# A change to a kernel

A Trainium2 kernel in raw Bass. Each change is traced through the code before it is run; then its result is given, and at the end why.

## The inputs

From the reference program:

~~~python
D_MODEL = 1024
BATCH = 1
SEQ = 256
DEPTH = 1
D_RNN = D_MODEL
N_RNN_BLOCKS = 8
RNN_BLOCK = D_RNN // N_RNN_BLOCKS
RNN_CONV_W = 4
LRU_C = 8.0
D_CONF = D_MODEL
CONF_CONV_W = 31
N_GROUPS = 4
EXPERTS_PER_GROUP = 8
N_EXPERTS = N_GROUPS * EXPERTS_PER_GROUP
TOP_K_IN_GROUP = 2
D_EXPERT = 256
RMS_EPS = 1e-6
LN_EPS = 1e-5
SPLITS = (D_RNN, 2 * D_RNN, 2 * D_RNN + D_CONF, 2 * D_RNN + 2 * D_CONF,
          2 * D_RNN + 2 * D_CONF + D_MODEL)
D_IN_PROJ = 2 * D_RNN + 2 * D_CONF + 2 * D_MODEL
kernel_name = "hawk_conformer_hmoe_block"
_drawn_inputs = setup_inputs
def setup_inputs(seed: int = 0) -> dict:
    key = jax.random.key(seed)
    ks = jax.random.split(key, 24)
    f32 = jnp.float32
    L = DEPTH
    def nrm(k, shape, scale):
        return jax.random.normal(k, shape, f32) * scale
    a0 = jax.random.uniform(ks[6], (L, D_RNN), f32, 0.9, 0.999)
    return {
        "x": jax.random.normal(ks[0], (BATCH, SEQ, D_MODEL), f32),
        "g_mix": 1.0 + nrm(ks[1], (L, D_MODEL), 0.01),
        "w_in": nrm(ks[2], (L, D_MODEL, D_IN_PROJ), D_MODEL ** -0.5),
        "rnn_conv_w": nrm(ks[3], (L, RNN_CONV_W, D_RNN), RNN_CONV_W ** -0.5),
        "rnn_conv_b": nrm(ks[4], (L, D_RNN), 0.01),
        "lru_w_r": nrm(ks[5], (L, N_RNN_BLOCKS, RNN_BLOCK, RNN_BLOCK), RNN_BLOCK ** -0.5),
        "lru_b_r": nrm(ks[7], (L, N_RNN_BLOCKS, RNN_BLOCK), 0.01),
        "lru_w_i": nrm(ks[8], (L, N_RNN_BLOCKS, RNN_BLOCK, RNN_BLOCK), RNN_BLOCK ** -0.5),
        "lru_b_i": nrm(ks[9], (L, N_RNN_BLOCKS, RNN_BLOCK), 0.01),
        "lru_a_param": jnp.log(a0) - jnp.log1p(-a0),
        "w_rnn_out": nrm(ks[10], (L, D_RNN, D_MODEL), D_RNN ** -0.5),
        "conf_conv_w": nrm(ks[11], (L, CONF_CONV_W, D_CONF), CONF_CONV_W ** -0.5),
        "conf_conv_b": nrm(ks[12], (L, D_CONF), 0.01),
        "conf_ln_g": 1.0 + nrm(ks[13], (L, D_CONF), 0.01),
        "conf_ln_b": nrm(ks[14], (L, D_CONF), 0.01),
        "w_conf_out": nrm(ks[15], (L, D_CONF, D_MODEL), D_CONF ** -0.5),
        "w_out": nrm(ks[16], (L, D_MODEL, D_MODEL), D_MODEL ** -0.5),
        "g_ffn": 1.0 + nrm(ks[17], (L, D_MODEL), 0.01),
        "w_group_router": nrm(ks[18], (L, D_MODEL, N_GROUPS), D_MODEL ** -0.5),
        "b_group_router": nrm(ks[19], (L, N_GROUPS), 0.01),
        "w_expert_router": nrm(ks[20], (L, D_MODEL, N_EXPERTS), D_MODEL ** -0.5),
        "b_expert_router": nrm(ks[21], (L, N_EXPERTS), 0.01),
        "w_gate": nrm(ks[22], (L, N_EXPERTS, D_MODEL, D_EXPERT), D_MODEL ** -0.5),
        "w_up": nrm(ks[23], (L, N_EXPERTS, D_MODEL, D_EXPERT), D_MODEL ** -0.5),
        "w_down": nrm(jax.random.fold_in(key, 99), (L, N_EXPERTS, D_EXPERT, D_MODEL), D_EXPERT ** -0.5),
        "g_final": 1.0 + nrm(jax.random.fold_in(key, 100), (D_MODEL,), 0.01),
    }
def setup_inputs(seed=0):
    import zlib
    import numpy as np
    out = dict(_drawn_inputs(seed))
    spreads = {}
    factors = {'g_mix': 12.03,
     'rnn_conv_b': 8.801,
     'lru_b_r': 36.98,
     'lru_b_i': 29.551,
     'conf_ln_g': 200.0,
     'conf_ln_b': 200.0,
     'b_group_router': 21.568,
     'b_expert_router': 64.0,
     'g_final': 181.31,
     'conf_conv_b': 8.0,
     'g_ffn': 8.0}
    for name, (base, spread) in spreads.items():
        noise = np.random.default_rng([zlib.crc32(name.encode()), seed]).standard_normal(out[name].shape)
        drawn = base * np.exp(spread * noise) if base else spread * noise
        out[name] = __import__('jax').numpy.asarray(drawn.astype(out[name].dtype))
    for name, factor in factors.items():
        out[name] = (out[name] * factor).astype(out[name].dtype)
    return out
~~~

## The kernel

This version passes the check below. Parts that the changes do not touch are left out, as marked.

~~~python
from contextlib import ExitStack
import concourse.bass as bass
from concourse import mybir
F32 = mybir.dt.float32
F32R = mybir.dt.float32r
BF16 = mybir.dt.bfloat16
I32 = mybir.dt.int32
ALU = mybir.AluOpType
ACT = mybir.ActivationFunctionType
ENG = mybir.EngineType
AX = mybir.AxisListType.X
P = 128
T = 256
TC = T // P
D = 1024
KC = D // P
CONVW = 31
RNNW = 4
LRU_C = 8.0
RMS_EPS = 1e-6
LN_EPS = 1e-5
NG = 4
NE = 32
PER_GROUP = NE // NG
FE = 256
FC = FE // P
SLOTS = 64
QUAD = 4
NQ = NE // QUAD
PANEL = 2048
PN = PANEL // KC
SEG = D // PN
NMIX = 9 * SEG
UNITS = 6
RING = 8
SPAN = 4
SPAN_UNITS = SPAN * UNITS
EXTRA = 20
LOW = 6
K_RNN, K_GELU, K_GA, K_GB, K_YA, K_YB, K_WOUT = (n * SEG for n in range(2, 9))
SPLIT = [1, 2, 3] + list(range(K_GA, NMIX))
HI_SLOT, MIX_SLOT = SEG, 2 * SEG
R_GMIX, R_RCB, R_RCW, R_BR, R_BI, R_A, R_CCB, R_LNG, R_LNB, R_GFFN, R_CCW = 0, 1, 2, 6, 7, 8, 9, 10, 11, 12, 13
NROW = R_CCW + CONVW
def bcast(ap, axis, n):
    shape = list(ap.shape)
    shape[axis] = n
    return ap.broadcast_to(shape)
def build(nc, x, g_mix, w_in, rnn_conv_w, rnn_conv_b, lru_w_r, lru_b_r, lru_w_i, lru_b_i, lru_a_param,
# ... lines 50 to 54 left out
    def sb(name, shape, dt=F32, where=None):
        return (where or stack).enter_context(nc.sbuf_tensor(name, shape, dt))
    def loop(engine, lo, hi):
        return nc.Fori(lo, hi, engines=(engine,), hint_back_edge=True)
    def sem(name):
        return stack.enter_context(nc.semaphore(name))
    with stack:
# ... lines 62 to 65 left out
            hres = sb("hres", [P, TC, D], F32, alias)
            actT = sb("actT", [P, KC, T], F32, alias)
        extra = sb("extra", [P, 2, PANEL])
        par = sb("par", [P, KC, NROW])
        ident = sb("ident", [P, P])
        ones = sb("ones", [P, P])
# ... lines 72 to 75 left out
        stat = sb("stat", [P, 20])
# ... lines 77 to 84 left out
        u_hi = sb("u_hi", [P, KC, T], F32R, mixer_mem)
        u_lo = sb("u_lo", [P, KC, T], F32R, mixer_mem)
        MIXER = [("bufG", 0), ("cpad", CONVW - 1), ("bufC", 0), ("bufA", RNNW - 1), ("gateA", 0),
# ... lines 88 to 91 left out
        bufG_r, cpad_r, bufC_r, bufA_r, gateA_r, _, _, _ = (
            sb(name + "_r", [P, KC, T + pad], F32R, mixer_mem) for name, pad in MIXER)
        vecs = bufB[0:NROW, 0:4, :].rearrange("p a b -> p (a b)")
        rdiag = bufD[:, 0, :].rearrange("p (t a) -> p t a", t=TC)
        lruw = gateB[:, :, :].rearrange("p (w a) (h j) -> p w (a h) j", w=2, h=2)
        lsc = sb("lsc", [P, 8, KC], F32, mixer_mem)
        cacc = sb("cacc", [P, 2, T], F32, mixer_mem)
        lnw = sb("lnw", [P, 3, T], F32, mixer_mem)
# ... lines 100 to 122 left out
        ps = stack.enter_context(nc.psum_tensor("ps", [P, 8, 512], F32))
        x_in = [sem(f"x_in{tc}") for tc in range(TC)]
        vec_in = sem("vec_in")
# ... lines 126 to 133 left out
        gp_step = sem("gp_step")
        dve_step = sem("dve_step")
        act_step = sem("act_step")
        dve_rdiag = sem("dve_rdiag")
        pe_rstd = sem("pe_rstd")
        dve_rstd = sem("dve_rstd")
        dve_u = sem("dve_u")
        pe_par = sem("pe_par")
        par_ready = sem("par_ready")
        act_ssq = sem("act_ssq")
        dve_var = sem("dve_var")
        act_std = sem("act_std")
        act_whi = sem("act_whi")
        dve_wlo = sem("dve_wlo")
        act_split = sem("act_split")
        dve_split = sem("dve_split")
# ... lines 150 to 154 left out
        pe_chunk = sem("pe_chunk")
        act_evac = sem("act_evac")
# ... lines 157 to 212 left out
        def rows_by_chunk(w):
            return w.rearrange("(k p) n -> p k n", p=P)
        win_v = rows_by_chunk(w_in[0])
        tail_v = [rows_by_chunk(w[0]) for w in (w_rnn_out, w_conf_out, w_out)]
        SEG_RNN, SEG_GELU, SEG_CVAL, SEG_CGATE, SEG_GA, SEG_GB = range(6)
        C_HALVES = (slice(0, KC // 2), slice(KC // 2, KC))
        def unit(u):
            return ring[:, 2 * u:2 * u + 2, :] if u < LOW else ring_high[:, 2 * (u - LOW):2 * (u - LOW) + 2, :]
        def slot_kn(t, s):
            return t[:, s, :].rearrange("p (k n) -> p k n", k=KC)
        param_rows = [(R_GMIX, g_mix), (R_CCW, conf_conv_w[0]), (R_RCW, rnn_conv_w[0]), (R_RCB, rnn_conv_b),
                      (R_CCB, conf_conv_b), (R_GFFN, g_ffn),
                      (R_BR, lru_b_r.rearrange("l h j -> l (h j)")),
                      (R_BI, lru_b_i.rearrange("l h j -> l (h j)")), (R_A, lru_a_param),
                      (R_LNG, conf_ln_g), (R_LNB, conf_ln_b)]
        block = stack.enter_context(nc.Block())
        @block.sync
        def _(sp):
            for tc in range(TC):
                sp.dma_start(hres[:, tc, :], x_v[:, tc, :]).then_inc(x_in[tc], 16)
            for r, v in param_rows[:5]:
                sp.dma_start(vecs[r:r + v.shape[0], :], v).then_inc(vec_in, 16)
            def load_unit(g, n):
                pair, part = n % UNITS // 3, n % 3
                dst, full = (extra[:, :, :], extra_full) if n == EXTRA else (unit(n % RING), ex_full[n % RING])
                for j in range(2):
                    e = g % NQ * QUAD + (2 * pair + j)
                    for h in range(2):
                        if part < 2:
                            src = (w_gate, w_up)[h][0, bass.ds(e, 1), :, :].rearrange("a (k p) n -> p (a k) n", p=P)
                            src = src[:, part * KC // 2:(part + 1) * KC // 2, :]
                            d = dst.rearrange("p a (k n) -> p (a k) n", n=4 * FE)[:, :, (2 * j + h) * FE:(2 * j + h + 1) * FE]
                        else:
                            src = w_down[0, bass.ds(e, 1), :, :].rearrange("a (f p) n -> p (a f) n", p=P)[:, h, :]
                            d = dst[:, j, h * D:(h + 1) * D]
                        sp.dma_start(d, src).then_inc(full, 16)
            def place_free(first, n):
                if n % SPAN_UNITS == (EXTRA + RING) % SPAN_UNITS:
                    return
                before = n - (SPAN_UNITS if n == EXTRA else RING)
                g, pair, part = first + before // UNITS, before % UNITS // 3, before % 3
                if part < 2:
                    sp.wait_ge((pe_gu_half, pe_gu)[part], g * 2 + (pair + 1))
                else:
                    sp.wait_ge(pe_down, g * 2 + (pair + 2))
            order = [(seg, p) for p in range(SEG) for seg in (SEG_CVAL, SEG_CGATE)]
            order += [(seg, p) for seg in (SEG_RNN, SEG_GELU, SEG_GA, SEG_GB, 6, 7, 8) for p in range(SEG)]
            for k in range(NMIX):
                if k >= SEG:
                    sp.wait_ge(pe_chunk, KC + 2 * (k - SEG + 1))
                seg, p = order[k]
                if seg < 6:
                    src = win_v[:, :, seg * D + p * PN: seg * D + (p + 1) * PN]
                else:
                    src = tail_v[seg - 6][:, :, p * PN:(p + 1) * PN]
                sp.dma_start(slot_kn(ring, MIX_SLOT + k % SEG), src).then_inc(mixw_full[k % SEG], 16)
                if k in (K_RNN, K_RNN + SEG // 2):
                    load_unit(0, (k - K_RNN) // 2)
                if k == K_YB + 1:
                    load_unit(LOW // UNITS, LOW)
            sp.wait_ge(pe_chunk, KC + 8 * KC)
            sp.wait_ge(dve_yb, 1)
            sp.dma_start(gffn[:, :], bcast(g_ffn, 0, P)).then_inc(gains_in, 16)
            sp.dma_start(gfin[:, :], bcast(g_final.rearrange("(a d) -> a d", a=1), 0, P)).then_inc(gains_in, 16)
            load_unit((LOW + 1) // UNITS, LOW + 1)
            for p in (1, 3):
                sp.wait_ge(pe_wout, 2 * (p + 1))
                for s in (HI_SLOT + p, MIX_SLOT + p):
                    load_unit(0, s // 2)
            sp.wait_ge(pe_h_in, 1)
            load_unit(EXTRA // UNITS, EXTRA)
            sp.wait_ge(dve_rankT, 1)
            for q in range(NQ):
                sp.dma_start(rank_q[:, q, :], rankT[q * QUAD:(q + 1) * QUAD, :]).then_inc(rankq_in, 16)
            for n in range(RING, SPAN_UNITS):
                if n != EXTRA:
# ... lines 289 to 303 left out
        def _(gp):
            n = [0]
            def link(ins):
                n[0] += 1
                ins.then_inc(gp_step, 1)
                gp.wait_ge(gp_step, n[0])
            link(gp.memset(ident[:, :], 0.0))
            link(gp.memset(ones[:, :], 1.0))
            link(gp.affine_select(out=ident[:, :], in_=ident[:, :], compare_op=ALU.not_equal, fill=1.0, base=0,
                                  pattern=[[-1, P]], channel_multiplier=1))
            link(gp.memset(ones_b[:, :], 1.0))
            link(gp.affine_select(out=tri_b[:, :], in_=ones_b[:, :], compare_op=ALU.is_gt, fill=0.0, base=0,
                                  pattern=[[1, P]], channel_multiplier=-1))
            link(gp.memset(bufA[:, :, 0:RNNW - 1], 0.0))
            link(gp.memset(cpad[:, :, 0:CONVW - 1], 0.0))
            link(gp.iota(iota_s[:, :], pattern=[[1, SLOTS]], base=1, channel_multiplier=0,
                         allow_small_or_imprecise_dtypes=True))
            link(gp.iota(desc[:, :], pattern=[[-1, NE]], base=NE, channel_multiplier=0,
                         allow_small_or_imprecise_dtypes=True))
            for half in (slice(0, SLOTS), slice(SLOTS, P)):
                link(gp.iota(slot_no[half, :], pattern=[[0, 1]], base=1, channel_multiplier=1,
                             allow_small_or_imprecise_dtypes=True))
            link(gp.tensor_scalar(selT[:, :, :].rearrange("p a (b t) -> p (a b) t", b=TC),
                                  bcast(ones[:, :].rearrange("p (a t) -> p a t", a=1), 1, 2 * TC),
                                  0.0, None, ALU.mult))
            gp.memset(wslot[:, :], 0.0).then_inc(dve_ws, 1)
            gp.wait_ge(dve_ws, 1)
            link(gp.memset(pair_row[:, :, :], 0.0))
            link(gp.affine_select(out=pair_row[:, :, :].rearrange("q a (b s) -> q (a b) s", b=2),
                                  in_=pair_row[:, :, :].rearrange("q a (b s) -> q (a b) s", b=2),
                                  compare_op=ALU.not_equal, fill=1.0, base=0,
                                  pattern=[[-1, QUAD], [0, SLOTS]], channel_multiplier=1))
            gp.wait_ge(mixw_full[SEG - 1], 16)
            gp.dma_start(lruw[:, 0, :, :], lru_w_r[0].rearrange("h i j -> i h j")).then_inc(lruw_in, 16)
            gp.dma_start(lruw[:, 1, :, :], lru_w_i[0].rearrange("h i j -> i h j")).then_inc(lruw_in, 16)
            gp.dma_start(wrt[:, :, 0:NG], rows_by_chunk(w_group_router[0])).then_inc(router_in, 16)
            gp.dma_start(wrt[:, :, NG:], rows_by_chunk(w_expert_router[0])).then_inc(router_in, 16)
            gp.dma_start(brt[:, 0:NG], bcast(b_group_router, 0, P)).then_inc(router_in, 16)
            gp.dma_start(brt[:, NG:], bcast(b_expert_router, 0, P)).then_inc(router_in, 16)
        @block.scalar
        def _(act):
            for r, v in param_rows[5:]:
                act.dma_start(vecs[r:r + v.shape[0], :], v).then_inc(vec_in, 16)
            def ready(func, n):
                act.activation(stat[:, 16 + n:17 + n], ones[:, 0:1], func)
            act.wait_ge(gp_step, 2)
            ready(ACT.Sqrt, 0)
            for tc in range(TC):
                act.wait_ge(x_in[tc], 16)
                act.activation(gateA[:, 4 * tc:4 * tc + 4, :].rearrange("p a b -> p (a b)"), hres[:, tc, :], ACT.Square,
                               accum_out=stat[:, tc:tc + 1]).then_inc(act_ssq, 1)
            act.wait_ge(dve_var, 1)
            act.activation(stat[:, 4:6], stat[:, 2:4], ACT.Sqrt).then_inc(act_std, 1)
            act.wait_ge(pe_chunk, KC)
            act.wait_ge(par_ready, 1)
            for c in range(KC):
                act.activation(actT[:, c, :], ps[:, c % 4, c // 4 * T:(c // 4 + 1) * T], ACT.Copy,
                               scale=par[:, c, R_GMIX:R_GMIX + 1]).then_inc(act_evac, 1)
            def take_conformer(i):
                for b in range(4):
                    act.wait_ge(pe_chunk, i * 4 + (KC + b + 1))
                    c = bass.ds(i * 2 + b % 2, 1)
                    d = cpad[:, c, CONVW - 1:] if b < 2 else gateA[:, c, :]
                    act.activation(d.rearrange("p a b -> p (a b)"), ps[:, b, 0:T],
                                   ACT.Copy if b < 2 else ACT.Sigmoid).then_inc(act_evac, 1)
            def weight_hi(k):
                act.wait_ge(mixw_full[k % SEG], 16 * (k // SEG + 1))
                act.activation(ring_r[:, HI_SLOT + k % SEG, :], ring[:, MIX_SLOT + k % SEG, :], ACT.Copy
                               ).then_inc(act_whi, 1)
            def take_panel(k, func, dst, before=None):
                for m in (2 * k, 2 * k + 1):
                    c = m % KC
                    act.wait_ge(pe_chunk, KC + m + 1)
                    if before:
                        before(c)
                    act.activation(dst[:, c, 0:T], ps[:, m % 4, 0:T], func).then_inc(act_evac, 1)
            def take_ga(p):
                take_panel(K_GA + p, ACT.Sigmoid, gateA, before=lambda c: act.wait_ge(dve_cmul, c + 1))
            def take_gb(p):
                take_panel(K_GB + p, ACT.Sigmoid, gateB)
            def take_ya(p):
                take_panel(K_YA + p, ACT.Copy, bufD)
            act.wait_ge(dve_u, KC)
            act.activation(u_hi[:, :, :], actT[:, :, :], ACT.Copy).then_inc(act_split, 1)
            for k in SPLIT[:3]:
                weight_hi(k)
            act.wait_ge(dve_labs, 1)
            act.activation(lsc[:, 1, :], lsc[:, 0, :], ACT.Exp, scale=-1.0).then_inc(act_lexp, 1)
            ready(ACT.Sigmoid, 3)
            def first_taps(i):
                act.wait_ge(dve_cmul, i * 2 + 2)
                for c in (2 * i, 2 * i + 1):
                    act.activation(bufC[:, c, :], cpad[:, c, 0:T], ACT.Identity, scale=par[:, c, R_CCW:R_CCW + 1],
                                   bias=par[:, c, R_CCB:R_CCB + 1]).then_inc(act_ctap, 1)
            def take_rnn(i):
                for b in range(4):
                    c = i * 4 + b
                    act.wait_ge(pe_chunk, 3 * KC + c + 1)
                    act.activation(bufA[:, c, RNNW - 1:], ps[:, b, 0:T], ACT.Copy).then_inc(act_evac, 1)
                    act.wait_ge(act_evac, 3 * KC + c + 1)
                    act.activation(bufB[:, c, :], bufA[:, c, 0:T], ACT.Identity, scale=par[:, c, R_RCW:R_RCW + 1],
                                   bias=par[:, c, R_RCB:R_RCB + 1]).then_inc(act_tap, 1)
            act.wait_ge(gp_step, 7)
            take_conformer(0)
            first_taps(0)
# ... lines 409 to 477 left out
            for p in range(SEG):
                weight_hi(K_YB + 2 + p)
                for c in (2 * p, 2 * p + 1):
                    act.wait_ge(dve_yb, 2 * c + 2)
                    act.activation(bufA_r[:, c, 0:T], gateA[:, c, :], ACT.Copy).then_inc(act_split, 1)
            weight_hi(K_WOUT + 2)
            weight_hi(K_WOUT + 3)
            def squares(p):
                for tc in range(TC):
                    act.wait_ge(dve_h, 2 * p + tc + 1)
                    act.activation(gateB[:, 2 * p + tc, :], hres[:, tc, p * PN:(p + 1) * PN], ACT.Square,
                                   accum_out=ssp[:, tc, p:p + 1]).then_inc(act_ssq, 1)
            def take_hT(p):
                for c in (2 * p, 2 * p + 1):
                    act.wait_ge(pe_hT, c + 1)
                    act.activation(actT[:, c, :], ps[:, c % 2, 0:T], ACT.Copy).then_inc(act_hT, 1)
            ready(ACT.Sqrt, 1)
            for p in range(SEG):
                squares(p)
                if p:
                    take_hT(p - 1)
            act.wait_ge(dve_var, 2)
            act.activation(stat[:, 4:6], stat[:, 2:4], ACT.Sqrt).then_inc(act_std, 1)
            take_hT(SEG - 1)
            act.wait_ge(dve_rstd2, 1)
# ... lines 503 to 513 left out
            def weighted_hi(pair, downs, weights):
                act.wait_ge(pe_down, downs)
                act.wait_ge(dve_ws, weights)
                act.activation(y_hi[:, :], ps[:, 6:8, :].rearrange("p a b -> p (a b)"), ACT.Copy,
                               scale=wslot[:, pair:pair + 1]).then_inc(act_yhi, 1)
            act.wait_ge(dve_rankT, 1)
            with loop(ENG.Activation, 0, n_rounds * NQ) as g:
# ... lines 521 to 542 left out
            for tc in range(TC):
# ... lines 544 to 546 left out
                act.wait_ge(dve_fin, 2 * tc + 1)
                act.activation(stat[:, 4 + tc:5 + tc], stat[:, 2 + tc:3 + tc], ACT.Sqrt).then_inc(act_fstd, 1)
        @block.vector
        def _(v):
            n = [0]
            def step(ins):
                n[0] += 1
                ins.then_inc(dve_step, 1)
                return n[0]
            def link(ins):
                v.wait_ge(dve_step, step(ins))
            def weight_lo(k):
                v.wait_ge(act_whi, SPLIT.index(k) + 1)
                v.tensor_tensor(ring_r[:, MIX_SLOT + k % SEG, :], ring[:, MIX_SLOT + k % SEG, :],
                                ring_r[:, HI_SLOT + k % SEG, :].bitcast(F32), ALU.subtract).then_inc(dve_wlo, 1)
            def operand_lo(count, lo, full, hi):
                v.wait_ge(act_split, count)
                v.tensor_tensor(lo, full, hi.bitcast(F32), ALU.subtract).then_inc(dve_split, 1)
            v.wait_ge(act_ssq, TC)
            v.tensor_scalar(stat[:, 2:4], stat[:, 0:2], 1.0 / D, RMS_EPS, ALU.mult, ALU.add
                            ).then_inc(dve_var, 1)
            v.wait_ge(pe_par, 1)
            v.tensor_copy(par[:, :, :].rearrange("p k r -> p (k r)"), ps[:, 7, 0:KC * NROW]).then_inc(par_ready, 1)
            v.wait_ge(act_std, 1)
            link(v.reciprocal(stat[:, 6:8], stat[:, 4:6]))
            v.wait_ge(gp_step, 3)
            for tc in range(TC):
                v.tensor_scalar(rdiag[:, tc, :], ident[:, :], stat[:, 6 + tc:7 + tc], None, ALU.mult
                                ).then_inc(dve_rdiag, 1)
            v.wait_ge(pe_rstd, 1)
            v.tensor_copy(lnw[:, 2, :], ps[:, 6, 0:T]).then_inc(dve_rstd, 1)
            v.wait_ge(dve_rstd, 1)
            for c in range(KC):
                v.wait_ge(act_evac, c + 1)
                v.tensor_tensor(actT[:, c, :], actT[:, c, :], lnw[:, 2, :], ALU.mult).then_inc(dve_u, 1)
            v.wait_ge(par_ready, 1)
            a_par = par[:, :, R_A:R_A + 1].rearrange("p k r -> p (k r)")
            link(v.tensor_scalar(lsc[:, 2, :], a_par, -1.0, None, ALU.mult))
            v.tensor_tensor(lsc[:, 0, :], lsc[:, 2, :], a_par, ALU.max).then_inc(dve_labs, 1)
            v.wait_ge(dve_u, KC)
            operand_lo(1, u_lo[:, :, :], actT[:, :, :], u_hi[:, :, :])
            for k in SPLIT[:3]:
                weight_lo(k)
            v.wait_ge(act_lexp, 1)
# ... lines 591 to 601 left out
            v.scalar_tensor_tensor(out=lsc[:, 7, :], in0=lsc[:, 6, :], scalar=-2.0 * LRU_C,
                                   in1=lsc[:, 3, :], op0=ALU.mult, op1=ALU.add).then_inc(dve_lsc, 1)
            def conv(lo, hi, src, acc, dst, taps, w_row, b_row, before, done, between={}, first=0, start=None):
                per = 2 * (taps - 1 - first)
                base = n[0] - lo * per
# ... lines 607 to 626 left out
            def gated(i):
                v.wait_ge(act_evac, i * 4 + (KC + 4))
                for j in range(2):
                    cc = bass.ds(i * 2 + j, 1)
                    c = cpad[:, cc, CONVW - 1:].rearrange("p a b -> p (a b)")
                    v.tensor_tensor(c, c, gateA[:, cc, :].rearrange("p a b -> p (a b)"), ALU.mult
                                    ).then_inc(dve_cmul, 1)
            def conformer_conv(lo, hi, before, **how):
                conv(lo, hi, cpad, lambda c, j: cacc[:, j:j + 1, :], lambda c, j: cpad[:, c, CONVW - 1:],
                     CONVW, R_CCW, R_CCB, before, dve_conv, **how)
# ... lines 637 to 641 left out
            def tap_and_sums(i):
                v.wait_ge(act_ctap, i * 2 + 2)
                v.wait_ge(dve_conv, i * 2)
# ... lines 645 to 649 left out
            def input_and_sums(i):
                v.wait_ge(dve_cmul, KC)
                v.wait_ge(dve_conv, KC - 2)
# ... lines 653 to 702 left out
            for p in range(SEG):
                for tc in range(TC):
                    v.wait_ge(pe_wout, 2 * p + tc + 1)
                    hcol = hres[:, tc, p * PN:(p + 1) * PN]
                    v.tensor_tensor(hcol, hcol, ps[:, 4 + tc, 0:PN], ALU.add).then_inc(dve_h, 1)
                if p == 0:
                    weight_lo(K_WOUT + 3)
# ... lines 710 to 715 left out
                for tc in range(TC):
                    v.wait_ge(dve_h, 2 * p + tc + 1)
                    cols = slice(p * PN, (p + 1) * PN)
                    v.tensor_tensor(hg[:, tc, cols], hres[:, tc, cols], gffn[:, cols], ALU.mult).then_inc(dve_hg, 1)
            v.wait_ge(act_ssq, TC + 2 * SEG)
            link(v.tensor_reduce(stat[:, 0:2], ssp[:, :, :], AX, ALU.add))
            v.tensor_scalar(stat[:, 2:4], stat[:, 0:2], 1.0 / D, RMS_EPS, ALU.mult, ALU.add).then_inc(dve_var, 1)
            v.wait_ge(act_std, 2)
            v.reciprocal(stat[:, 6:8], stat[:, 4:6]).then_inc(dve_rstd2, 1)
            v.wait_ge(dve_rstd2, 1)
            def hn_low(tc, half):
                cols = slice(half * D // 2, (half + 1) * D // 2)
                v.wait_ge(act_hn, tc + 1)
                v.scalar_tensor_tensor(out=hn_lo[:, tc, cols], in0=hg[:, tc, cols], scalar=stat[:, 6 + tc:7 + tc],
                                       in1=hn_hi[:, tc, cols].bitcast(F32), op0=ALU.mult, op1=ALU.subtract
                                       ).then_inc(dve_hn, 1)
            def col(k):
                return stat[:, k:k + TC].rearrange("p (t a) -> p t a", a=1)
# ... lines 734 to 741 left out
            def first_of(dst, src, top, width, tmp):
                link(v.tensor_tensor(rt[:, tmp, :, 0:width], src, bcast(top, 2, width), ALU.is_equal))
                d = bcast(desc[:, 0:width].rearrange("p (a w) -> p a w", a=1), 1, TC)
                link(v.tensor_tensor(rt[:, tmp, :, 0:width], rt[:, tmp, :, 0:width], d, ALU.mult))
                link(v.tensor_reduce(stat[:, 14:16], rt[:, tmp, :, 0:width], AX, ALU.max))
                link(v.tensor_tensor(dst, rt[:, tmp, :, 0:width], bcast(col(14), 2, width), ALU.is_equal))
# ... lines 748 to 774 left out
            def fill_sel(q):
                for tc in range(TC):
                    ins = v.tensor_tensor(
                        sel[:, tc, :].rearrange("p (e s) -> p e s", s=SLOTS),
                        bcast(rank[:, tc, q].rearrange("p (e a) -> p e a", a=1), 2, SLOTS),
                        bcast(iota_s[:, :].rearrange("p (a s) -> p a s", a=1), 1, QUAD), ALU.is_equal)
                return ins
# ... lines 782 to 813 left out
            def weighted_lo(pair, yhis):
                v.wait_ge(act_yhi, yhis)
                v.scalar_tensor_tensor(out=y_lo[:, :], in0=ps[:, 6:8, :].rearrange("p a b -> p (a b)"),
                                       scalar=wslot[:, pair:pair + 1], in1=y_hi[:, :].bitcast(F32),
                                       op0=ALU.mult, op1=ALU.subtract).then_inc(dve_ylo, 1)
# ... lines 819 to 850 left out
            for tc in range(TC):
# ... lines 852 to 854 left out
                v.wait_ge(act_fstd, tc + 1)
                v.reciprocal(stat[:, 6 + tc:7 + tc], stat[:, 4 + tc:5 + tc]).then_inc(dve_fin, 1)
                v.wait_ge(dve_fin, 2 * tc + 2)
                for half in range(2):
# ... lines 859 to 861 left out
                                           op0=ALU.mult, op1=ALU.mult).then_inc(dve_out, 1)
        @block.tensor
        def _(pe):
            def keep_warm(n):
                for _ in range(n):
                    pe.matmul(ps[:, 5, 0:P], ones[:, :], ones[:, :], start=True, stop=True)
            pe.wait_ge(gp_step, 3)
            keep_warm(7)
            for tc in range(TC):
                pe.wait_ge(x_in[tc], 16)
                for c in range(KC):
                    last = pe.transpose(ps[:, c % 4, c // 4 * T + tc * P:c // 4 * T + (tc + 1) * P],
                                        hres[:, tc, c * P:(c + 1) * P], ident[:, :])
            last.then_inc(pe_chunk, KC)
            pe.wait_ge(vec_in, 16 * 11)
            for c in range(KC):
                last = pe.transpose(ps[:, 7, c * NROW:(c + 1) * NROW], vecs[:, c * P:(c + 1) * P],
                                    ident[0:NROW, 0:NROW])
            last.then_inc(pe_par, 1)
            keep_warm(6)
            for tc in range(TC):
                pe.wait_ge(dve_rdiag, tc + 1)
                last = pe.matmul(ps[:, 6, tc * P:(tc + 1) * P], ones[:, :], rdiag[:, tc, :], start=True, stop=True)
            last.then_inc(pe_rstd, 1)
            keep_warm(7)
            def whole_panel(s, p, first=False):
                pe.wait_ge(mixw_full[p], s * 16 + 16)
                w = slot_kn(ring, MIX_SLOT + p)
                for m in (2 * p, 2 * p + 1):
                    pe.wait_ge(act_evac, s * KC + max(KC + m - 3, KC))
                    for k in range(KC):
                        if first:
                            pe.wait_ge(dve_u, k + 1)
                        last = pe.matmul(ps[:, m % 4, 0:T], w[:, k, (m % 2) * P:(m % 2 + 1) * P],
                                         actT[:, k, :], start=(k == 0), stop=(k == KC - 1))
                    last.then_inc(pe_chunk, 1)
            def split_products(dst, w_hi, w_lo, x_hi, x_lo, before=None):
                for k in range(KC):
                    if before:
                        before(k)
                    pe.matmul(dst, w_hi(k), x_hi(k), start=(k == 0), stop=False)
                    pe.matmul(dst, w_hi(k), x_lo(k), start=False, stop=False)
                    last = pe.matmul(dst, w_lo(k), x_hi(k), start=False, stop=(k == KC - 1))
                return last
            def split_panel(k, x_hi, x_lo, before):
                pe.wait_ge(dve_wlo, SPLIT.index(k) + 1)
                w_hi, w_lo = slot_kn(ring_r, HI_SLOT + k % SEG), slot_kn(ring_r, MIX_SLOT + k % SEG)
                for m in (2 * k, 2 * k + 1):
                    before(m)
                    cols = slice((m % 2) * P, (m % 2 + 1) * P)
                    split_products(ps[:, m % 4, 0:T], lambda c: w_hi[:, c, cols], lambda c: w_lo[:, c, cols],
                                   lambda c: x_hi[:, c, 0:T], lambda c: x_lo[:, c, 0:T]).then_inc(pe_chunk, 1)
            def evac_bank(m):
                pe.wait_ge(act_evac, KC + max(m - 3, 0))
            whole_panel(0, 0, first=True)
            pe.wait_ge(dve_split, 1)
            for k in SPLIT[:3]:
                split_panel(k, u_hi, u_lo, evac_bank)
            with loop(ENG.PE, 1, K_GA // SEG) as s:
                for p in range(SEG):
                    whole_panel(s, p)
            def recurrence_gates():
                pe.wait_ge(lruw_in, 32)
                for m in range(2 * KC):
                    c, w = m // 2, m % 2
                    if w == 0:
                        pe.wait_ge(dve_conv4, c + 1)
                    if m >= 4:
                        pe.wait_ge(act_lru, m - 3)
                    pe.matmul(ps[:, 4 + m % 4, 0:T], lruw[:, w, c, :], bufB[:, c, :], start=True, stop=True
                              ).then_inc(pe_lru, 1)
            def channel_sums(src, bank):
                for c in range(KC):
                    last = pe.matmul(ps[:, bank, 0:T], ones[:, :], src[:, c, :], start=(c == 0), stop=(c == KC - 1))
                last.then_inc(pe_sum, 1)
# ... lines 937 to 943 left out
                if k == K_YA - 1:
                    pe.wait_ge(act_sq, 1)
                    channel_sums(bufB, 5)
            pe.wait_ge(dve_split, 2)
            for k in range(K_YA, K_YB):
                split_panel(k, bufA_r, bufG_r, evac_bank)
            pe.wait_ge(dve_split, 4)
            def yb_bank(m):
                m -= 2 * K_YB
                if m < 4:
                    pe.wait_ge(act_evac, 8 * KC + m - 3)
                else:
                    pe.wait_ge(dve_yb, 2 * (m - 3) - 1)
            for k in range(K_YB, K_WOUT):
                split_panel(k, cpad_r, bufC_r, yb_bank)
            def h_transposes(p):
                for c in (2 * p, 2 * p + 1):
                    if c >= 2:
                        pe.wait_ge(act_hT, c - 1)
                    for tc in range(TC):
                        pe.wait_ge(dve_h, 2 * p + tc + 1)
                        last = pe.transpose(ps[:, c % 2, tc * P:(tc + 1) * P], hres[:, tc, c * P:(c + 1) * P],
                                            ident[:, :])
                    last.then_inc(pe_hT, 1)
            def logits(p):
                for c in (2 * p, 2 * p + 1):
                    pe.wait_ge(act_hT, c + 1)
                    for tc in range(TC):
                        last = pe.matmul(ps[:, 2 + tc, 0:NG + NE], actT[:, c, tc * P:(tc + 1) * P], wrt[:, c, :],
                                         start=(c == 0), stop=(c == KC - 1))
                return last
            for p in range(SEG):
                pe.wait_ge(dve_wlo, SPLIT.index(K_WOUT + p) + 1)
                w_hi, w_lo = slot_kn(ring_r, HI_SLOT + p), slot_kn(ring_r, MIX_SLOT + p)
                for tc in range(TC):
                    if p:
                        pe.wait_ge(dve_h, 2 * (p - 1) + tc + 1)
                    tok = slice(tc * P, (tc + 1) * P)
                    split_products(ps[:, 4 + tc, 0:PN], lambda k: bufA_r[:, k, tok], lambda k: gateA_r[:, k, tok],
                                   lambda k: w_hi[:, k, :], lambda k: w_lo[:, k, :],
                                   before=(lambda k: pe.wait_ge(dve_split, 4 + k + 1)) if p == tc == 0 else None
                                   ).then_inc(pe_wout, 1)
                if p >= 1:
                    h_transposes(p - 1)
# ... lines 988 to 993 left out
            logits(SEG - 1).then_inc(pe_logit, 1)
            pe.wait_ge(gp_step, 14)
            for b in (6, 7):
                last = pe.matmul(ps[:, b, :], selT[:, 0, 0:P], selT[:, :, :].rearrange("p a t -> p (a t)"),
# ... lines 998 to 1020 left out
            def scatter(pair, y, halves=(0, 1), stop=False):
                for nn in halves:
                    for tc in range(TC):
                        last = pe.matmul(ps[:, 2 * tc + nn, :], selT[:, pair, tc * P:(tc + 1) * P],
                                         y[:, nn * 512:(nn + 1) * 512], start=False, stop=stop,
                                         skip_group_check=True)
                last.then_inc(pe_scat, 1)
# ... lines 1028 to 1033 left out
                def wait_unit(n):
                    n += u * UNITS
                    if n == EXTRA:
                        pe.wait_ge(extra_full, i * 64 + 64)
                        return extra
                    loads = SPAN_UNITS // RING - (n % RING == EXTRA % RING)
                    pe.wait_ge(ex_full[n % RING], i * (64 * loads) + 64 * (n // RING + 1))
                    return unit(n % RING)
# ... lines 1042 to 1112 left out
_INS = ["x", "g_mix", "w_in", "rnn_conv_w", "rnn_conv_b", "lru_w_r", "lru_b_r", "lru_w_i", "lru_b_i",
# ... lines 1114 to 1116 left out
def kernel(**inputs):
# ... lines 1118 to 1122 left out
    for name in _INS:
        a = np.ascontiguousarray(inputs[name])
        arrays[f"in_{name}"] = a
        args.append(nc.dram_tensor(f"in_{name}", a.shape, mybir.dt.from_np(a.dtype), kind="ExternalInput").ap())
    shape = inputs["x"].shape
    out = nc.dram_tensor("out", shape, F32, kind="ExternalOutput").ap()
# ... lines 1129 to 1132 left out
~~~

## The check

Each version is built for the chip and then run in the instruction-level simulator with its race detector on. The run must end, and the outputs must be finite and agree with the reference within bounds. A version can fail by a data race, a semaphore race, a deadlock, NaN or inf, wrong values, a read of memory that it has not written, or a refusal by the build. The simulator fills memory that was never written with NaN and refuses most reads of bytes that still belong to an earlier tile.

## Change 1, to the kernel above

~~~diff
--- before.py
+++ after.py
@@ -92,7 +92,8 @@
         bufG_r, cpad_r, bufC_r, bufA_r, gateA_r, _, _, _ = (
             sb(name + "_r", [P, KC, T + pad], F32R, mixer_mem) for name, pad in MIXER)
         vecs = bufB[0:NROW, 0:4, :].rearrange("p a b -> p (a b)")
-        rdiag = bufD[:, 0, :].rearrange("p (t a) -> p t a", t=TC)
+        gmix = bufD[:, 0:4, :].rearrange("p a b -> p (a b)")
+        u_tok = bufC[:, :, :].rearrange("p (t a) b -> p t (a b)", t=TC)
         lruw = gateB[:, :, :].rearrange("p (w a) (h j) -> p w (a h) j", w=2, h=2)
         lsc = sb("lsc", [P, 8, KC], F32, mixer_mem)
         cacc = sb("cacc", [P, 2, T], F32, mixer_mem)
@@ -134,10 +135,12 @@
         gp_step = sem("gp_step")
         dve_step = sem("dve_step")
         act_step = sem("act_step")
-        dve_rdiag = sem("dve_rdiag")
-        pe_rstd = sem("pe_rstd")
+        gmix_in = sem("gmix_in")
         dve_rstd = sem("dve_rstd")
-        dve_u = sem("dve_u")
+        dve_utok = sem("dve_utok")
+        pe_uT = sem("pe_uT")
+        act_uT = sem("act_uT")
+        dve_uT = sem("dve_uT")
         pe_par = sem("pe_par")
         par_ready = sem("par_ready")
         act_ssq = sem("act_ssq")
@@ -216,6 +219,8 @@
         tail_v = [rows_by_chunk(w[0]) for w in (w_rnn_out, w_conf_out, w_out)]
         SEG_RNN, SEG_GELU, SEG_CVAL, SEG_CGATE, SEG_GA, SEG_GB = range(6)
         C_HALVES = (slice(0, KC // 2), slice(KC // 2, KC))
+        def uT_pair(t, b):
+            return t[:, 2 * b:2 * b + 2, :].rearrange("p a b -> p (a b)")
         def unit(u):
             return ring[:, 2 * u:2 * u + 2, :] if u < LOW else ring_high[:, 2 * (u - LOW):2 * (u - LOW) + 2, :]
         def slot_kn(t, s):
@@ -230,8 +235,6 @@
         def _(sp):
             for tc in range(TC):
                 sp.dma_start(hres[:, tc, :], x_v[:, tc, :]).then_inc(x_in[tc], 16)
-            for r, v in param_rows[:5]:
-                sp.dma_start(vecs[r:r + v.shape[0], :], v).then_inc(vec_in, 16)
             def load_unit(g, n):
                 pair, part = n % UNITS // 3, n % 3
                 dst, full = (extra[:, :, :], extra_full) if n == EXTRA else (unit(n % RING), ex_full[n % RING])
@@ -266,6 +269,9 @@
                 else:
                     src = tail_v[seg - 6][:, :, p * PN:(p + 1) * PN]
                 sp.dma_start(slot_kn(ring, MIX_SLOT + k % SEG), src).then_inc(mixw_full[k % SEG], 16)
+                if k == 0:
+                    for r, v in param_rows[:5]:
+                        sp.dma_start(vecs[r:r + v.shape[0], :], v).then_inc(vec_in, 16)
                 if k in (K_RNN, K_RNN + SEG // 2):
                     load_unit(0, (k - K_RNN) // 2)
                 if k == K_YB + 1:
@@ -342,6 +348,7 @@
             gp.dma_start(brt[:, NG:], bcast(b_expert_router, 0, P)).then_inc(router_in, 16)
         @block.scalar
         def _(act):
+            act.dma_start(gmix, bcast(g_mix, 0, P)).then_inc(gmix_in, 16)
             for r, v in param_rows[5:]:
                 act.dma_start(vecs[r:r + v.shape[0], :], v).then_inc(vec_in, 16)
             def ready(func, n):
@@ -352,13 +359,17 @@
                 act.wait_ge(x_in[tc], 16)
                 act.activation(gateA[:, 4 * tc:4 * tc + 4, :].rearrange("p a b -> p (a b)"), hres[:, tc, :], ACT.Square,
                                accum_out=stat[:, tc:tc + 1]).then_inc(act_ssq, 1)
-            act.wait_ge(dve_var, 1)
-            act.activation(stat[:, 4:6], stat[:, 2:4], ACT.Sqrt).then_inc(act_std, 1)
-            act.wait_ge(pe_chunk, KC)
-            act.wait_ge(par_ready, 1)
-            for c in range(KC):
-                act.activation(actT[:, c, :], ps[:, c % 4, c // 4 * T:(c // 4 + 1) * T], ACT.Copy,
-                               scale=par[:, c, R_GMIX:R_GMIX + 1]).then_inc(act_evac, 1)
+                act.wait_ge(dve_var, tc + 1)
+                act.activation(stat[:, 4 + tc:5 + tc], stat[:, 2 + tc:3 + tc], ACT.Sqrt).then_inc(act_std, 1)
+            for b in range(2):
+                act.wait_ge(pe_uT, b + 1)
+                act.activation(uT_pair(actT, b), ps[:, 4 + b, :], ACT.Copy).then_inc(act_uT, 1)
+            for b in range(4):
+                if b < 2:
+                    act.wait_ge(pe_uT, b + 1)
+                else:
+                    act.wait_ge(dve_uT, b - 1)
+                act.activation(uT_pair(u_hi, b), ps[:, 4 + b, :], ACT.Copy).then_inc(act_evac, 2)
             def take_conformer(i):
                 for b in range(4):
                     act.wait_ge(pe_chunk, i * 4 + (KC + b + 1))
@@ -383,8 +394,6 @@
                 take_panel(K_GB + p, ACT.Sigmoid, gateB)
             def take_ya(p):
                 take_panel(K_YA + p, ACT.Copy, bufD)
-            act.wait_ge(dve_u, KC)
-            act.activation(u_hi[:, :, :], actT[:, :, :], ACT.Copy).then_inc(act_split, 1)
             for k in SPLIT[:3]:
                 weight_hi(k)
             act.wait_ge(dve_labs, 1)
@@ -496,7 +505,7 @@
                 squares(p)
                 if p:
                     take_hT(p - 1)
-            act.wait_ge(dve_var, 2)
+            act.wait_ge(dve_var, TC + 1)
             act.activation(stat[:, 4:6], stat[:, 2:4], ACT.Sqrt).then_inc(act_std, 1)
             take_hT(SEG - 1)
             act.wait_ge(dve_rstd2, 1)
@@ -560,31 +569,32 @@
                 v.tensor_tensor(ring_r[:, MIX_SLOT + k % SEG, :], ring[:, MIX_SLOT + k % SEG, :],
                                 ring_r[:, HI_SLOT + k % SEG, :].bitcast(F32), ALU.subtract).then_inc(dve_wlo, 1)
             def operand_lo(count, lo, full, hi):
-                v.wait_ge(act_split, count)
+                v.wait_ge(act_split, count - 1)
                 v.tensor_tensor(lo, full, hi.bitcast(F32), ALU.subtract).then_inc(dve_split, 1)
-            v.wait_ge(act_ssq, TC)
-            v.tensor_scalar(stat[:, 2:4], stat[:, 0:2], 1.0 / D, RMS_EPS, ALU.mult, ALU.add
-                            ).then_inc(dve_var, 1)
+            for tc in range(TC):
+                v.wait_ge(act_ssq, tc + 1)
+                v.tensor_scalar(stat[:, 2 + tc:3 + tc], stat[:, tc:tc + 1], 1.0 / D, RMS_EPS, ALU.mult, ALU.add
+                                ).then_inc(dve_var, 1)
+                v.wait_ge(act_std, tc + 1)
+                v.reciprocal(stat[:, 6 + tc:7 + tc], stat[:, 4 + tc:5 + tc]).then_inc(dve_rstd, 1)
+                v.wait_ge(dve_rstd, tc + 1)
+                if tc == 0:
+                    v.wait_ge(gmix_in, 16)
+                v.scalar_tensor_tensor(out=u_tok[:, tc, :], in0=hres[:, tc, :], scalar=stat[:, 6 + tc:7 + tc],
+                                       in1=gmix, op0=ALU.mult, op1=ALU.mult).then_inc(dve_utok, 1)
+            for b in (2, 3):
+                v.wait_ge(pe_uT, b + 1)
+                v.tensor_copy(uT_pair(actT, b), ps[:, 4 + b, :]).then_inc(dve_uT, 1)
+            for b in range(4):
+                v.wait_ge(act_evac, 2 * b + 2)
+                v.tensor_tensor(uT_pair(u_lo, b), ps[:, 4 + b, :], uT_pair(u_hi, b).bitcast(F32), ALU.subtract
+                                ).then_inc(dve_split, 1)
             v.wait_ge(pe_par, 1)
             v.tensor_copy(par[:, :, :].rearrange("p k r -> p (k r)"), ps[:, 7, 0:KC * NROW]).then_inc(par_ready, 1)
-            v.wait_ge(act_std, 1)
-            link(v.reciprocal(stat[:, 6:8], stat[:, 4:6]))
-            v.wait_ge(gp_step, 3)
-            for tc in range(TC):
-                v.tensor_scalar(rdiag[:, tc, :], ident[:, :], stat[:, 6 + tc:7 + tc], None, ALU.mult
-                                ).then_inc(dve_rdiag, 1)
-            v.wait_ge(pe_rstd, 1)
-            v.tensor_copy(lnw[:, 2, :], ps[:, 6, 0:T]).then_inc(dve_rstd, 1)
-            v.wait_ge(dve_rstd, 1)
-            for c in range(KC):
-                v.wait_ge(act_evac, c + 1)
-                v.tensor_tensor(actT[:, c, :], actT[:, c, :], lnw[:, 2, :], ALU.mult).then_inc(dve_u, 1)
             v.wait_ge(par_ready, 1)
             a_par = par[:, :, R_A:R_A + 1].rearrange("p k r -> p (k r)")
             link(v.tensor_scalar(lsc[:, 2, :], a_par, -1.0, None, ALU.mult))
             v.tensor_tensor(lsc[:, 0, :], lsc[:, 2, :], a_par, ALU.max).then_inc(dve_labs, 1)
-            v.wait_ge(dve_u, KC)
-            operand_lo(1, u_lo[:, :, :], actT[:, :, :], u_hi[:, :, :])
             for k in SPLIT[:3]:
                 weight_lo(k)
             v.wait_ge(act_lexp, 1)
@@ -720,7 +730,7 @@
             v.wait_ge(act_ssq, TC + 2 * SEG)
             link(v.tensor_reduce(stat[:, 0:2], ssp[:, :, :], AX, ALU.add))
             v.tensor_scalar(stat[:, 2:4], stat[:, 0:2], 1.0 / D, RMS_EPS, ALU.mult, ALU.add).then_inc(dve_var, 1)
-            v.wait_ge(act_std, 2)
+            v.wait_ge(act_std, TC + 1)
             v.reciprocal(stat[:, 6:8], stat[:, 4:6]).then_inc(dve_rstd2, 1)
             v.wait_ge(dve_rstd2, 1)
             def hn_low(tc, half):
@@ -862,39 +872,38 @@
                                            op0=ALU.mult, op1=ALU.mult).then_inc(dve_out, 1)
         @block.tensor
         def _(pe):
-            def keep_warm(n):
+            def keep_warm(n, bank=5):
                 for _ in range(n):
-                    pe.matmul(ps[:, 5, 0:P], ones[:, :], ones[:, :], start=True, stop=True)
+                    pe.matmul(ps[:, bank, 0:P], ones[:, :], ones[:, :], start=True, stop=True)
             pe.wait_ge(gp_step, 3)
-            keep_warm(7)
+            keep_warm(12, bank=3)
             for tc in range(TC):
-                pe.wait_ge(x_in[tc], 16)
+                pe.wait_ge(dve_utok, tc + 1)
                 for c in range(KC):
-                    last = pe.transpose(ps[:, c % 4, c // 4 * T + tc * P:c // 4 * T + (tc + 1) * P],
-                                        hres[:, tc, c * P:(c + 1) * P], ident[:, :])
-            last.then_inc(pe_chunk, KC)
-            pe.wait_ge(vec_in, 16 * 11)
-            for c in range(KC):
-                last = pe.transpose(ps[:, 7, c * NROW:(c + 1) * NROW], vecs[:, c * P:(c + 1) * P],
-                                    ident[0:NROW, 0:NROW])
-            last.then_inc(pe_par, 1)
-            keep_warm(6)
-            for tc in range(TC):
-                pe.wait_ge(dve_rdiag, tc + 1)
-                last = pe.matmul(ps[:, 6, tc * P:(tc + 1) * P], ones[:, :], rdiag[:, tc, :], start=True, stop=True)
-            last.then_inc(pe_rstd, 1)
-            keep_warm(7)
+                    last = pe.transpose(ps[:, 4 + c // 2, c % 2 * T + tc * P:c % 2 * T + (tc + 1) * P],
+                                        u_tok[:, tc, c * P:(c + 1) * P], ident[:, :])
+                    if tc == TC - 1 and c % 2:
+                        last.then_inc(pe_uT, 1)
+            keep_warm(1, bank=3)
+            def parameter_columns():
+                pe.wait_ge(vec_in, 16 * 11)
+                pe.wait_ge(dve_split, 4)
+                for c in range(KC):
+                    last = pe.transpose(ps[:, 7, c * NROW:(c + 1) * NROW], vecs[:, c * P:(c + 1) * P],
+                                        ident[0:NROW, 0:NROW])
+                last.then_inc(pe_par, 1)
             def whole_panel(s, p, first=False):
                 pe.wait_ge(mixw_full[p], s * 16 + 16)
                 w = slot_kn(ring, MIX_SLOT + p)
                 for m in (2 * p, 2 * p + 1):
-                    pe.wait_ge(act_evac, s * KC + max(KC + m - 3, KC))
+                    if not first:
+                        pe.wait_ge(act_evac, s * KC + max(KC + m - 3, KC))
                     for k in range(KC):
-                        if first:
-                            pe.wait_ge(dve_u, k + 1)
+                        if first and k % 2 == 0:
+                            pe.wait_ge(act_uT if k < 4 else dve_uT, k % 4 // 2 + 1)
                         last = pe.matmul(ps[:, m % 4, 0:T], w[:, k, (m % 2) * P:(m % 2 + 1) * P],
                                          actT[:, k, :], start=(k == 0), stop=(k == KC - 1))
-                    last.then_inc(pe_chunk, 1)
+                    last.then_inc(pe_chunk, KC + 1 if first and m == 0 else 1)
             def split_products(dst, w_hi, w_lo, x_hi, x_lo, before=None):
                 for k in range(KC):
                     if before:
@@ -914,7 +923,7 @@
             def evac_bank(m):
                 pe.wait_ge(act_evac, KC + max(m - 3, 0))
             whole_panel(0, 0, first=True)
-            pe.wait_ge(dve_split, 1)
+            parameter_columns()
             for k in SPLIT[:3]:
                 split_panel(k, u_hi, u_lo, evac_bank)
             with loop(ENG.PE, 1, K_GA // SEG) as s:
@@ -944,10 +953,10 @@
                 if k == K_YA - 1:
                     pe.wait_ge(act_sq, 1)
                     channel_sums(bufB, 5)
-            pe.wait_ge(dve_split, 2)
+            pe.wait_ge(dve_split, 4 + 1)
             for k in range(K_YA, K_YB):
                 split_panel(k, bufA_r, bufG_r, evac_bank)
-            pe.wait_ge(dve_split, 4)
+            pe.wait_ge(dve_split, 4 + 3)
             def yb_bank(m):
                 m -= 2 * K_YB
                 if m < 4:
@@ -981,7 +990,7 @@
                     tok = slice(tc * P, (tc + 1) * P)
                     split_products(ps[:, 4 + tc, 0:PN], lambda k: bufA_r[:, k, tok], lambda k: gateA_r[:, k, tok],
                                    lambda k: w_hi[:, k, :], lambda k: w_lo[:, k, :],
-                                   before=(lambda k: pe.wait_ge(dve_split, 4 + k + 1)) if p == tc == 0 else None
+                                   before=(lambda k: pe.wait_ge(dve_split, 4 + 3 + k + 1)) if p == tc == 0 else None
                                    ).then_inc(pe_wout, 1)
                 if p >= 1:
                     h_transposes(p - 1)
~~~

### Trace

1. Hunks in order.
 - `rdiag` goes; `gmix` = bufD chunks 0-3 ([P,1024]) and `u_tok` = bufC as [P,2,1024] arrive.
 - Semaphores `dve_rdiag`, `pe_rstd`, `dve_u` go; `gmix_in`, `dve_utok`, `pe_uT`, `act_uT`, `dve_uT` arrive.
 - `uT_pair` gives two chunks as 512 columns.
 - SP moves its five `vecs` DMAs to just after the k=0 panel.
 - ACT gains the `gmix` DMA, a per-tc Sqrt, and copies of banks 4-7 to `actT` and `u_hi`; its whole `u_hi` copy goes.
 - `dve_var` and `act_std` later waits become TC+1.
 - DVE: `operand_lo` waits `count - 1`; per-tc norm chain; copies of banks 6, 7; four `u_lo` subtracts; `par` copy moved later.
 - PE: warm-up moves to bank 3, transposes read `u_tok` into banks 4-7, `parameter_columns` follows the first panel, and `dve_split` waits rise by 3.

2. `gmix` operand. `bcast(g_mix, 0, P)` turns (1,1024) into (128,1024), the form already used for `g_ffn`. bufD chunks 0-3 hold 4*256 = 1024 columns. DVE waits `gmix_in` 16, the full increment of one DMA. `vecs` lies in bufB, so the two sets of DMA writes are disjoint.

3. Norm chain, tc=0. ACT waits x_in[0], squares, `act_ssq` 1. DVE waits 1, writes stat 2, `dve_var` 1. ACT waits 1, writes stat 4, `act_std` 1. DVE waits 1, reciprocal into stat 6, `dve_rstd` 1, waits it, writes `u_tok[:,0,:]`, `dve_utok` 1. For tc=1 every count is 2 and the columns are 1, 3, 5, 7. DVE has no `x_in` wait of its own; is its `hres` read ordered? ACT's square waited for x_in[tc] and DVE waited for that square. The same-engine reciprocal-to-scalar dependency, which the Trainium skill's VectorE page says a DRAIN does not protect, is closed by `v.wait_ge(dve_rstd, tc + 1)`. No cycle: each wait is on the preceding link.

4. Operands of the new `scalar_tensor_tensor`: `hres` and `gmix` both in SBUF from partition 0, scalar a [P,1] column. Legal. `u_tok` chunk 4t+a, column b is token-major column a*256+b, matching `hres` width 1024.

5. Transposes. PE waits gp_step 3 (ident, ones written), then 12 warm matmuls in bank 3. For tc=0 c=0..7 go to bank 4+c//2, columns c%2*256; for tc=1 they start at c%2*256+128. c=7, tc=1 covers columns 384..511 of bank 7. Increments at c=1,3,5,7 of tc=1 make `pe_uT` 1..4, one per finished bank. A start flag clears bits, not data, per the Trainium skill's PSUM page, so the tc=0 half survives.

6. Bank conflicts between readers. ACT reads 4, 5 for `actT` while PE may write 6 or 7. DVE reads 6 at `pe_uT` 3 and 7 at 4. ACT's `u_hi` reads: b=0,1 of banks 4, 5 (DVE has not touched them, since its `u_lo` b=0 waits `act_evac` 2); b=2 waits `dve_uT` 1, b=3 waits `dve_uT` 2, so DVE has left the bank. DVE `u_lo` b waits `act_evac` 2b+2: 2, 4, 6, 8, each when ACT has left bank 4+b. No pair meets in one bank. Each subtract has one PSUM and one SBUF input, within the one-PSUM-input rule.

7. First panel. m=0 and 1 use banks 0, 1, never used before. For k=0,2 the waits are `act_uT` 1, 2; for k=4,6 `dve_uT` 1, 2; odd k share the pair. Chunks 0-3 come from ACT, 4-7 from DVE: matched. `pe_chunk` gets 9 at m=0 and 1 at m=1, total 10 = KC+2, the old total. SP's k=4 wait is KC+2 = 10; `take_conformer(0)` b=0 waits 9.

8. `parameter_columns` writes bank 7. Are its readers done? `dve_split` 4 means the last subtract has ended, which itself followed `act_evac` 8. All reads of the transposed `u_tok` in banks 4-7 are then complete, so later `recurrence_gates` writes to banks 4-6 are covered too. `vec_in` 176 = 16*11: SP 5 plus ACT 6 rows. DVE copies bank 7 only after `pe_par`.

9. Deadlock around `par`. DVE issues its four subtracts before waiting for `pe_par`, and these need only ACT evacuation. PE reaches `parameter_columns` after mixw_full[0] and the copies. ACT runs `weight_hi` for 1, 2, 3 on DMA alone, then waits `dve_labs`, which DVE raises after `par_ready`. DVE then does `weight_lo`; PE's split panel needs `dve_wlo` 1, and for m=4 `act_evac` 9, given by `take_conformer(0)` b=0, which waits `pe_chunk` 9. No loop. SP's moved DMAs sit after k=0, before any wait of SP.

10. ACT lost `par_ready`. Its first printed `par` use is in `first_taps`, after `act.wait_ge(dve_labs, 1)`, and DVE raises that after its own `par_ready` wait. Ordered.

11. `act_evac`: four increments of 2 total 8 = KC, so later counts hold. `act_split` lost its one increment and `operand_lo` subtracts one: old 2 becomes 1. `dve_split` goes from 1 to 4 for `u_lo`: old 2, 4, 4+k+1 become 5, 7, 7+k+1, as written. `dve_var` and `act_std` have 2 early increments, so the ffn ones are the third: TC+1 = 3. `act_ssq` keeps TC early increments.

12. Reuse of the borrowed buffers. bufC is rewritten by `first_taps` after `dve_cmul` 2, which follows `pe_chunk` ≥ 12, after all transposes in PE order. bufD's `gmix` was read by DVE before `dve_utok`; the printed rewrite, `take_ya`, is far later. bufB is rewritten by `take_rnn` after `pe_chunk` 25, past the `vecs` transposes. The dropped DVE wait on gp_step 3 served only `ident`; the zero pad of cpad is reached through ACT's gp_step 7 and `act_evac` 12.

13. Bank 3 warm-up is followed by split m=3 with start=True on the same engine, and nobody reads it earlier. The removed `link(reciprocal)` lowers `n[0]` by one; `conv` takes `base` from `n[0]`. Part of `conv` and other direct waits are left out and stay unjudged.

14. Forecast: no fault is met in the printed lines. The riskiest new access is the three-way use of banks 4-7, above all the parameter transposes into bank 7, closed by `pe.wait_ge(dve_split, 4)` together with `v.wait_ge(act_evac, 2 * b + 2)`. The version is expected to pass.

Verdict before the run: it passes the check (chance of passing: 88 in 100).

### Result

The version passed the check.

## Why change 1 passed

A near version failed with a data race:

~~~text
PsumBankConflict: PSUM bank conflict (core 0): Activation READ(ps) and the earlier DVE READ(ps) both use PSUM bank 6, partitions 0-31, and nothing orders them: the earlier instruction is DVE instruction #7 and engine Activation is only synchronized with DVE instructions through #6.
Prior Instruction I-1172 : DVE TensorCopy wait:S[pe_uT]>=3 out=[dt.float32@actT_set+1024:[[2048, 128], [1, 512]]] in=[dt.float32@ps_set+3072:[[4096, 128], [1, 512]]]  update:S[dve_uT]++1
Current Instruction I-690 : ACT Activation out=[dt.float32r@u_hi_set+1024:[[2048, 128], [1, 512]]] in=[dt.float32@ps_set+3072:[[4096, 128], [1, 512]], 0, 1, 0] func=ActivationFunctionType.Copy  update:S[act_evac]+=2
~~~

From that version to this one:

~~~diff
--- before.py
+++ after.py
@@ -366,5 +366,8 @@
                 act.activation(uT_pair(actT, b), ps[:, 4 + b, :], ACT.Copy).then_inc(act_uT, 1)
             for b in range(4):
-                act.wait_ge(pe_uT, b + 1)
+                if b < 2:
+                    act.wait_ge(pe_uT, b + 1)
+                else:
+                    act.wait_ge(dve_uT, b - 1)
                 act.activation(uT_pair(u_hi, b), ps[:, 4 + b, :], ACT.Copy).then_inc(act_evac, 2)
             def take_conformer(i):
~~~

Banks 4 to 7 each have two readers on different engines. The rule, from the Trainium skill's PSUM page and repeated by the message, is that two engines may not be in one bank and quadrant together, even if both only read. The order within each bank decides the case.

Banks 6 and 7 were the easiest to break. DVE copies them to `actT` after `v.wait_ge(pe_uT, b + 1)`, and ACT then copies them to `u_hi`. In the near version ACT waited on `pe_uT` for every b. For b=2 both engines wait for `pe_uT` 3, so PE's increment releases both.

The message names that pair: I-1172, DVE TensorCopy with `wait:S[pe_uT]>=3`, and I-690, ACT Activation into `u_hi`, both on bank 6. ACT was synchronized with DVE only through #6, the six instructions of the norm chain. The copy is #7.

The passing version has `act.wait_ge(dve_uT, b - 1)` for b=2 and 3, which waits for the first and second DVE copy. The same pair on bank 7 was likely exposed too, but the message does not name it. For b=0 and 1, DVE first touches the bank in the `u_lo` subtract, behind `v.wait_ge(act_evac, 2 * b + 2)`. `pe.wait_ge(dve_split, 4)` keeps the parameter transposes out of bank 7 until the last subtract.

The trace in hindsight. The forecast was right. Step 6 decided it: it took each bank's readers in turn and named `dve_uT` 1 and 2 as what holds ACT off banks 6 and 7, the very wait that the near version lacked. Recounted and confirmed: `pe_chunk` 9 then 10, `act_evac` 8 from four increments of 2, `vec_in` 176, and `dve_split` 5, 7 and 7+k+1. Step 13 left part of `conv` and the other left-out waits unjudged. The pass settles that doubt in the simulator only; a chip run of either version is not run.

To carry over. When a change splits the evacuation of PSUM banks between ACT and DVE, list every reader of each bank and find a wait between each cross-engine pair, reads against reads included. A shared wait on the producer's semaphore releases both readers and orders neither.
